# A change to a kernel

A Trainium2 kernel in raw Bass. Each change is traced through the code before it is run; then its result is given, and at the end why.

## The inputs

From the reference program:

~~~python
D_MODEL = 2048
BATCH = 1
SEQ = 256
DEPTH = 1
CHUNK = 64
D_MIX = D_MODEL
D_A = D_MIX // 2
D_B = D_MIX - D_A
GROUP_DIM = 64
N_GROUPS_A = D_A // GROUP_DIM
N_GROUPS_B = D_B // GROUP_DIM
CONV_A_WIDTH = 3
CONV_B_WIDTH = 31
D_IN = 3 * D_A + 2 * D_B
D_FF = 4 * D_MODEL
EPS = 1e-6
HEAD_DIM = 128
H_A = 4
H_B = 6
H_C = 6
N_HEADS = H_A + H_B + H_C
H_SOFT = H_B + H_C
MIX_WIDTH = N_HEADS * HEAD_DIM
N_BRANCH = 3
D_FF_2 = -(-(8 * D_MODEL) // (3 * 256)) * 256
Q_BLOCK = 128
MOBA_BLOCK = 256
MOBA_TOPK = 3
MOBA_Q_CHUNK = 32
DILATIONS = ((128, 1), (512, 4), (2048, 16))
BAND_BLOCK = 128
N_BUCKETS = 32
MAX_DISTANCE = 2048
RMS_EPS = 1e-6
NEG_INF = -1e30
_drawn_inputs = setup_inputs
def setup_inputs(seed=0):
    out = dict(first_inputs(seed))
    for name, value in second_inputs(seed + 1).items():
        if name != "x":
            out[name + "_2"] = value
    return out
def setup_inputs(seed=0):
    import zlib
    import numpy as np
    out = dict(_drawn_inputs(seed))
    spreads = {}
    factors = {'ln_b_gain': 5.358,
     'ln_b_bias': 6.458,
     'mix_post_gain': 3.519,
     'mlp_pre_gain': 4.043,
     'mlp_post_gain': 4.452,
     'g_mix_2': 8.0,
     'q_gain_2': 8.0,
     'k_gain_2': 8.0,
     'g_ffn_2': 6.31}
    for name, (base, spread) in spreads.items():
        noise = np.random.default_rng([zlib.crc32(name.encode()), seed]).standard_normal(out[name].shape)
        drawn = base * np.exp(spread * noise) if base else spread * noise
        out[name] = __import__('jax').numpy.asarray(drawn.astype(out[name].dtype))
    for name, factor in factors.items():
        out[name] = (out[name] * factor).astype(out[name].dtype)
    return out
~~~

## The kernel

This version passes the check below. Parts that the changes do not touch are left out, as marked.

~~~python
from contextlib import ExitStack
import concourse.bass as bass
import numpy as np
# ... lines 4 to 9 stand in the diff
P = 128
D = 2048
S = 256
TT = S // P
W = 512
NCH = D // W
RING = 4
KS = 2
KT = D // P
SPU = KT // KS
EPS = 1e-6
D_A = D // 2
K_A, K_B = 3, 31
# ... lines 23 to 27 left out
SUM_RING, ADD_RING = 4, 3
FF1 = 4 * D
FF2 = 5632
# ... lines 31 to 34 left out
LINE = 384
# ... lines 36 to 38 left out
G_QG, G_KG = 360, 372
ROWS = (112, 124, 124, 24)
U_IN, U_OUT, U_MLP, U_QK, U_V, U_G0, U_B0, U_J, U_OUT2, U_FF = 0, 10, 14, 46, 54, 58, 61, 64, 82, 86
G_IN, G_OUT, G_MLP, G_QK, G_V, G_G0, G_B0, G_J, G_OUT2, G_FF = 0, 80, 112, 368, 432, 464, 488, 496, 592, 624
# ... lines 43 to 51 stand in the diff
def build_program(nc, t):
    ctx = ExitStack()
    with ctx:
        base = -(-nc.sbuf_base // 32) * 32
        ctx.enter_context(nc.sbuf_tensor("arena", [P, 207 * 256], F32))
        def at(name, kb, shape, dt=F32):
            return nc.alloc_sbuf_tensor_at(name, shape, dt, offset=base + int(kb * 1024))
        def ps(name, shape):
            return ctx.enter_context(nc.psum_tensor(name, shape, F32))
        def sem(name):
            return ctx.enter_context(nc.semaphore(name))
        raw = at("raw", 0, [P, RING, KS, W])
        w_hi = at("w_hi", 16, [P, RING, KS, W], F32R)
        w_lo = at("w_lo", 32, [P, RING, KS, W], F32R)
        a_hi = at("a_hi", 48, [P, KT, S], F32R)
        a_lo = at("a_lo", 64, [P, KT, S], F32R)
        b_hi = at("b_hi", 80, [P, KT, S], F32R)
        b_lo = at("b_lo", 96, [P, KT, S], F32R)
# ... lines 70 to 76 left out
        wide = at("wide", 112, [P, TT, NCH, W])
        fold = at("fold", 124, [P, 4, S])
        vv = at("vv", 112, [P, TT, D])
        h = at("h", 128, [P, TT, NCH, W])
# ... lines 81 to 84 left out
        dg = at("dg", 170, [P, TT, P])
        yb = at("yb", 153.5, [P, CT, S])
        tap_sum = [at("tap_sum0", 88, [P, 4, S]), at("tap_sum1", 92, [P, 4, S]),
# ... lines 88 to 93 stand in the diff
        gain = at("gain", 176, [P, D])
# ... lines 95 to 100 stand in the diff
        tri = at("tri", 192.5, [P, P])
        x0 = at("x0", 193, [P, 3 * P])
        x1 = at("x1", 194.5, [P, 3 * P])
# ... lines 104 to 109 left out
        junk = at("junk", 203, [P, TT, W], mybir.dt.bfloat16)
        ssq = at("ssq", 205, [P, 6, TT, NCH])
        rs = at("rs", 205.25, [P, 6, TT])
        ms = at("ms", 205.375, [P, 6, TT])
        half = at("half", 205.5, [P, TT])
        lnv = at("lnv", 205.53125, [P, TT])
# ... lines 116 to 125 left out
        acc = ps("acc", [P, 2, TT, W])
        tp = ps("tp", [P, 2, W])
        sc = ps("sc", [P, W])
        po = ps("po", [P, W])
# ... lines 130 to 134 left out
        evacuated = sem("evacuated")
        turned = sem("turned")
        split_hi = sem("split_hi")
# ... lines 138 to 143 stand in the diff
        pre_in = sem("pre_in")
        rows_in = sem("rows_in")
        line_in = sem("line_in")
# ... lines 147 to 184 left out
        w_up = t["w_up"][0].rearrange("(k p) n -> p k n", p=P)
        w_down = t["w_down"][0].rearrange("(k p) n -> p k n", p=P)
# ... lines 187 to 189 left out
        w_gu = t["w_gu_2"][0].rearrange("(k p) n -> p k n", p=P)
        w_dn2 = t["w_down_2"][0].rearrange("(k p) n -> p k n", p=P)
# ... lines 192 to 227 left out
        def _(sp):
            def load(s, g, src):
                ring = s % RING
                if g is not None:
                    sp.wait_ge(lo_ready, g - RING + 1)
# ... lines 233 to 238 stand in the diff
                load(c, None, w_in[:, ks(c), IN_COLS[0]:IN_COLS[0] + W])
            small = ((16, "mlp_pre_gain", KT), (32, "g_mix_2", KT), (48, "g_ffn_2", KT),
                     (64, "conv_b_bias", CT), (72, "ln_b_gain", CT), (80, "ln_b_bias", CT),
                     (88, "conv_a_w", K_A * CT))
            for r0, name, n in small:
                src = t[name][0]
                src = (src.rearrange("(c p) -> c p", p=P) if len(src.shape) == 1
                       else src.rearrange("k (c p) -> (k c) p", p=P))
                sp.dma_start(rows[r0:r0 + n, 0, :], src).then_inc(rows_in, 16)
            taps = t["conv_b_w"][0].rearrange("k (c p) -> (k c) p", p=P)
            for i in range(2):
                sp.dma_start(rows[0:124, 1 + i, :], taps[124 * i:124 * (i + 1), :]).then_inc(rows_in, 16)
            sp.dma_start(rows[0:H_SOFT, 3, :], t["q_gain_2"][0]).then_inc(rows_in, 16)
            sp.dma_start(rows[H_SOFT:2 * H_SOFT, 3, :], t["k_gain_2"][0]).then_inc(rows_in, 16)
            sp.dma_start(onehot[:, :], t["onehot"]).then_inc(line_in, 16)
            sp.dma_start(lmask[:, :], t["lmask"]).then_inc(line_in, 16)
            sp.dma_start(relb[:, :], t["rel_bias_2"]).then_inc(line_in, 16)
            for u in range(10):
                for s in range(SPU):
                    g = G_IN + u * SPU + s
                    if g >= RING:
                        load(g, g, w_in[:, ks(s), IN_COLS[u]:IN_COLS[u] + W])
            with sp.Fori(0, NCH // 2) as j:
                src = w_out[:, :, bass.ds(sp.snap(j * (2 * W)), 2 * W)]
                for i in range(2 * SPU):
# ... lines 264 to 279 stand in the diff
                    load(s, G_QK + j * SPU + s, src[:, ks(s)])
            for b in range(3):
                for s in range(SPU):
                    g = G_G0 + b * SPU + s
                    load(g, g, w_in2[:, ks(s), (3 + b) * D:(3 + b) * D + W])
            for s in range(SPU):
                load(s, G_B0 + s, w_br[:, ks(s), 0:W])
            with sp.Fori(1, NCH) as j:
                g = G_J - 4 * SPU + j * (4 * SPU)
                col = sp.snap((j - 1) * W)
                for b in range(3):
                    src = w_in2[:, :, (3 + b) * D + W:(4 + b) * D][:, :, bass.ds(col, W)]
                    for s in range(SPU):
                        load(s, g + (b * SPU + s), src[:, ks(s)])
                src = w_br[:, :, W:][:, :, bass.ds(col, W)]
                for s in range(SPU):
                    load(s, g + (3 * SPU + s), src[:, ks(s)])
            with sp.Fori(0, NCH) as j:
# ... lines 298 to 316 stand in the diff
                    load(g, g, w_gu[:, ks(s), c0:c0 + W])
            for j in range(NCH):
                for s in range(6):
                    g = G_DN3 + 6 * j + s
                    load(g, g, w_dn2[:, 2 * KT + KS * s:2 * KT + KS * s + KS, j * W:(j + 1) * W])
            for j in range(NCH):
                sp.wait_ge(h_ready, 3 * NCH + j + 1)
                sp.dma_start(out_v[:, :, j], h[:, :, j]).then_inc(out_stored, 16)
            sp.wait_ge(out_stored, 16 * NCH)
        @block.tensor
        def _(pe):
            def slots(g0, u, s_from, s_to, hi, lo, split0=None, n=SPU, k0=0, ring0=0, pair=0):
                if s_from == 0 and not (isinstance(u, int) and u < 2):
                    pe.wait_ge(evacuated, u - 1)
                for s in range(s_from, s_to):
                    if split0 is not None:
                        pe.wait_ge(split_lo, split0 + s + 1)
                    pe.wait_ge(lo_ready, g0 + (s + 1))
                    ring = (ring0 + s) % RING
                    for k in range(KS):
                        kt = k0 + KS * s + k
                        for tk in range(TT):
                            out = acc[:, pair, tk, :]
                            xh, xl = (part[:, kt, tk * P:(tk + 1) * P] for part in (hi, lo))
                            wh, wl = w_hi[:, ring, k, :], w_lo[:, ring, k, :]
                            nc.tensor.matmul(out, xh, wl, start=s == 0 and k == 0, stop=False)
                            nc.tensor.matmul(out, xh, wh, start=False, stop=False)
                            mm = nc.tensor.matmul(out, xl, wh, start=False,
                                                  stop=s == n - 1 and k == KS - 1)
                    mm.then_inc(slot_used, 1)
            def turn(src, need, free=None, banks=turn_banks[0]):
                pe.wait_ge(*need)
                for g in range(2):
                    if free is not None:
                        pe.wait_ge(free[0], free[1] + g)
                    for k in range(2):
                        for tk in range(TT):
                            c = (2 * g + k) * P
                            tr = nc.tensor.transpose(
                                banks[g][:, (2 * k + tk) * P:(2 * k + tk + 1) * P],
                                src[:, tk, c:c + P], ident[:, :])
                    tr.then_inc(turned, 1)
# ... lines 359 to 366 left out
            nc.tensor.transpose(sc[:, 0:KT], rows[0:KT, 0, :], ident[0:KT, 0:KT]).then_inc(cols_T, 1)
# ... lines 368 to 373 left out
            for i, n in enumerate(ROWS):
                tr = nc.tensor.transpose(sc[:, start:start + n], rows[0:n, i, :], ident[0:n, 0:n])
                start += n
            tr.then_inc(cols_T, 1)
# ... lines 378 to 405 left out
            for tk in range(TT):
                mm = nc.tensor.matmul(po[:, tk:tk + 1], fold[:, 0, tk * P:(tk + 1) * P],
# ... lines 408 to 417 left out
            out_slots(1, RING, SPU)
            for j in range(2, NCH):
                out_slots(j, 0, RING)
# ... lines 421 to 445 stand in the diff
            turn_residual(G_QK, U_QK, [(h_ready, NCH + c + 1) for c in range(NCH)], S_N2)
            pe.wait_ge(split_lo, S_N2 + SPU)
            with pe.Fori(0, NCH) as i:
                for p_ in range(2):
                    g, u = G_QK + i * (2 * SPU) + p_ * SPU, U_QK + i * 2 + p_
                    slots(g, u, SPU - 2, SPU, a_hi, a_lo, pair=p_)
                    slots(g + SPU, u + 1, 0, SPU - 2, a_hi, a_lo, pair=p_ ^ 1)
                    turn(zz, (z_ready, i * 2 + (21 + p_)), (took, i * 4 + (K_QK + 2 * p_ - 1)))
# ... lines 454 to 457 left out
            def attend(n):
# ... lines 459 to 473 left out
                if 0 <= m < H_STICK:
# ... lines 475 to 481 left out
                    nc.tensor.matmul(after[:, S:S + P], tri[:, :], x2[:, S:S + P], start=True,
                                     stop=True).then_inc(turned, 1)
                elif H_STICK <= m < NH:
                    pe.wait_ge(att_dve, att_dve_at["prob", m])
                    for to, frm in ((0, S), (P, 0), (S, P)):
                        tr = nc.tensor.transpose(tp[:, m % 2, to:to + P], x2[:, frm:frm + P],
                                                 ident[:, :])
                    tr.then_inc(turned, 1)
                m = n - 2
                if m >= 0:
# ... lines 492 to 497 left out
                    pe.wait_ge(split_lo, S_O + m)
# ... lines 499 to 508 left out
            def branches(g, u, ring0, pair0):
                s0 = 0
                for b, n in enumerate(BR_SLOTS):
                    slots(g + s0, u + b, 0, n, b_hi, b_lo, n=n, k0=KS * s0, ring0=ring0 + s0,
                          pair=(pair0 + b) % 2)
                    s0 += n
            pe.wait_ge(split_lo, S_O + NH)
            branches(G_B0, U_B0, 0, U_B0 % 2)
            with pe.Fori(1, NCH) as j:
                g, u = G_J - 4 * SPU + j * (4 * SPU), U_J - 6 + j * 6
                for b in range(3):
# ... lines 520 to 522 left out
                    slots(g + b * SPU, u + b, 2, SPU, a_hi, a_lo, pair=b % 2)
                branches(g + 3 * SPU, u + 3, 0, 1)
            for j in range(NCH):
                split0 = S_M if j == 0 else None
                slots(G_OUT2 + j * SPU, U_OUT2 + j, 0, 2, m_hi, m_lo, split0=split0, pair=j % 2)
                if j == 0:
                    turn(zz, (z_ready, 32), (split_lo, S_M + 5))
                else:
                    turn(h[:, :, j - 1, :], (h_ready, 2 * NCH + j), (split_lo, S_N3 + 2 * j - 3))
                slots(G_OUT2 + j * SPU, U_OUT2 + j, 2, SPU, m_hi, m_lo, split0=split0, pair=j % 2)
            def ff_block(b, pairs, down_slots):
                g, u = G_FF + b * (3 * NCH * SPU), U_FF + b * (3 * NCH)
                z, sp_ = 32 + b * NCH, S_FF + b * (2 * NCH)
                for j in range(2 * pairs):
                    split0 = S_N3 if b == 0 and j == 0 else None
# ... lines 538 to 553 stand in the diff
            ff_block(2, 3, 6)
        @block.scalar
        def _(act):
            def ticks(g0, s_from, s_to, ring0=0):
                for s in range(s_from, s_to):
                    ring = (ring0 + s) % RING
                    if isinstance(g0, int):
                        act.wait_ge(landed[ring], 16 * ((g0 + s) // RING + 1))
                        if g0 + s >= RING:
                            act.wait_ge(slot_used, g0 + s - RING + 1)
                    else:
                        act.wait_ge(landed[ring], g0 * 4 + 16 * (s // RING + 1))
                        act.wait_ge(slot_used, g0 + (s - RING + 1))
                    nc.scalar.activation(w_hi[:, ring], raw[:, ring], ACT.Copy).then_inc(hi_ready, 1)
            def evacuate(pair, used, dst, n=None, func=ACT.Copy):
                act.wait_ge(slot_used, used)
                if n is None:
                    nc.scalar.activation(dst, acc[:, pair], func).then_inc(evacuated, 1)
                    return
                for tk in range(TT):
                    a_ = nc.scalar.activation(dst[:, tk], acc[:, pair, tk], func,
                                              scale=rs[:, n, tk:tk + 1])
                a_.then_inc(evacuated, 1)
            def split(turned0, dst, k0, gain0=None, banks=turn_banks[0]):
                for g in range(2):
                    act.wait_ge(turned, turned0 + (g + 1))
                    if gain0 is None:
                        nc.scalar.activation(dst[:, bass.ds(k0 + 2 * g, 2), :].rearrange(
                            "p k s -> p (k s)"), banks[g], ACT.Copy).then_inc(split_hi, 1)
                        continue
                    for k in range(2):
                        kt = k0 + 2 * g + k
                        a_ = nc.scalar.activation(dst[:, kt, :], banks[g][:, k * S:(k + 1) * S],
# ... lines 587 to 592 stand in the diff
                        act.wait_ge(squared, before + (tk - 1))
                    nc.scalar.activation(junk[:, tk], src[:, tk], ACT.Square,
                                         accum_out=ssq[:, n, tk, c:c + 1]).then_inc(squared, 1)
            pre = t["mix_pre_gain"][0].rearrange("(c p) -> c p", p=P)
            act.dma_start(rows[0:KT, 0, :], pre).then_inc(pre_in, 16)
            act.wait_ge(const_set, 1)
            nc.scalar.activation(den[:, :], half[:, :], ACT.Copy)
            act.wait_ge(cols_ok, 1)
            for c in range(NCH):
                split(T_X + 2 * c, a_hi, 4 * c, G_MIXPRE, turn_banks[c % 2])
# ... lines 603 to 605 left out
            def scale_taps():
                for i, (half_, k) in enumerate(SCALED):
                    act.wait_ge(took, 2 * half_ + 2)
                    p_ = i // 2
                    if i % 2 == 0:
                        dst = tap_sum[p_ % SUM_RING]
                        if p_ >= SUM_RING:
                            act.wait_ge(pair_added, p_ - SUM_RING + 1)
                    else:
                        dst = tap_add[p_ % ADD_RING]
# ... lines 616 to 626 left out
            def evacuate_in(u):
                if u == 0:
                    act.wait_ge(rs_ok, 1)
                if u in (2, 4, 6, 8):
                    act.wait_ge(z_ready, u // 2)
                gates = u in (1, 3)
                evacuate(u % 2, G_IN + (u + 1) * SPU, ev[:, u % 2], 0, ACT.Sigmoid if gates else ACT.Copy)
            def take_product(i):
                dst, pad, c0 = (gT, K_B - 1, 4 * i) if i < 2 else (cvT, K_A - 1, 4 * (i - 2))
                if i in (0, 2):
                    act.wait_ge(const_set, 1)
                for g in range(2):
                    act.wait_ge(turned, T_IN + 2 * i + g + 1)
                    nc.scalar.activation(dst[:, c0 + 2 * g:c0 + 2 * g + 2, pad:pad + S],
                                         tp[:, g, :].rearrange("p (c s) -> p c s", c=2),
                                         ACT.Copy).then_inc(took, 1)
            for u in range(10):
# ... lines 644 to 668 left out
                if u >= 8:
                    for g in range(2):
                        act.wait_ge(ya, 2 * (u - 8) + g + 1)
                        k0 = 4 * (u - 8) + 2 * g
                        nc.scalar.activation(b_hi[:, k0:k0 + 2, :], yt[:, g], ACT.Copy
                                             ).then_inc(split_hi, 1)
            ticks(G_OUT, RING + 1, RING + 2)
            for c in range(CT):
# ... lines 677 to 681 left out
                if c % 2:
                    act.wait_ge(ln_act, 2 + c + 1)
                    nc.scalar.activation(b_hi[:, CT + c - 1:CT + c + 1, :], yb[:, c - 1:c + 1, :],
                                         ACT.Copy).then_inc(split_hi, 1)
# ... lines 686 to 700 left out
            def residual(n, g, turned0, gain0, before):
                ticks(g, 3, 4)
                for c in range(NCH):
                    split(turned0 + 2 * c, a_hi, 4 * c, gain0, turn_banks[c % 2])
                    if c >= 2:
                        ticks(g, 2 * c, 2 * c + 2)
                for c in range(NCH):
                    squares(n, c, h[:, :, c], before + 2 * c)
# ... lines 709 to 725 stand in the diff
                    act.wait_ge(ev_read, b * NCH + (4 + j + 1))
                    squares(3, j, wide[:, :, j], b * (2 * NCH) + (24 + 2 * j))
            mlp_block(0)
            with act.Fori(1, FF1 // D - 1) as b:
                mlp_block(b)
            mlp_block(FF1 // D - 1, True)
            residual(4, G_QK, T_N2, G_MIX2, 56)
            with act.Fori(0, NCH) as i:
                for p_ in range(2):
# ... lines 735 to 737 left out
                    act.wait_ge(z_ready, i * 2 + (20 + p_))
                    evacuate(p_, g + SPU, ev[:, p_], 4)
                    ticks(g, SPU + RING, 2 * SPU)
                    for q in range(2):
                        act.wait_ge(turned, T_QK + 2 * p_ + q + 1 + i * 4)
# ... lines 743 to 748 left out
            def attend(n):
# ... lines 750 to 752 left out
                elif H_STICK < n <= NH:
                    act.wait_ge(turned, T_ATT + n)
# ... lines 755 to 757 left out
                if n >= 2:
                    act.wait_ge(valued, n - 1)
                    nc.scalar.activation(b_hi[:, n - 2, :], po[:, 0:S], ACT.Copy).then_inc(split_hi, 1)
# ... lines 761 to 789 left out
            def merge(g, mstep0, z0, pair0):
                s0 = 0
                for b, n in enumerate(BR_SLOTS):
                    ticks(g, RING + s0, RING + s0 + n)
                    s0 += n
                    act.wait_ge(z_ready, z0)
# ... lines 796 to 803 left out
            with act.Fori(1, NCH) as j:
                g = G_J - 4 * SPU + j * (4 * SPU)
                for b in range(3):
                    ticks(g, RING + b * SPU, RING + b * SPU + 2)
                    if b == 0:
                        split(T_M - 2 + j * 2, m_hi, j * 4 - 4)
                    ticks(g, RING + b * SPU + 2, RING + (b + 1) * SPU)
                    act.wait_ge(z_ready, j + 28)
                    evacuate(b % 2, g + (b + 1) * SPU, gate[:, b], 4, ACT.Sigmoid)
                merge(g + 3 * SPU, j * 4, j + 28, 1)
            for j in range(NCH):
                g = G_OUT2 + j * SPU
                ticks(g, RING, RING + 2)
                if j == 0:
                    split(T_M + 6, m_hi, 12)
                ticks(g, RING + 2, RING + SPU)
                act.wait_ge(z_ready, 32)
                if j > 1:
                    act.wait_ge(h_ready, 2 * NCH + j - 1)
                evacuate(j % 2, g + SPU, ev[:, j % 2])
# ... lines 824 to 844 stand in the diff
                        if last:
                            act.wait_ge(h_ready, 3 * NCH + j - 1)
                        else:
                            act.wait_ge(ev_read, r + (j - 1))
                    evacuate(j % 2, g + s0, ev[:, j % 2])
            with act.Fori(0, 2) as b:
# ... lines 851 to 853 left out
        def _(dve):
            def tick(g0, s, ring0=0):
                ring = (ring0 + s) % RING
                dve.wait_ge(hi_ready, g0 + (s + 1))
                nc.vector.tensor_tensor(w_lo[:, ring], raw[:, ring], w_hi[:, ring].bitcast(F32),
                                        ALU.subtract).then_inc(lo_ready, 1)
            def ticks(g0, s_from, s_to):
                for s in range(s_from, s_to):
                    tick(g0, s)
            def split(split0, hi, lo, k0, gain0=None, banks=turn_banks[0]):
                for g in range(2):
                    dve.wait_ge(split_hi, split0 + (g + 1))
                    if gain0 is None:
                        hi_, lo_ = (x[:, bass.ds(k0 + 2 * g, 2), :].rearrange("p k s -> p (k s)")
                                    for x in (hi, lo))
                        nc.vector.tensor_tensor(lo_, banks[g], hi_.bitcast(F32), ALU.subtract
                                                ).then_inc(split_lo, 1)
                        continue
                    for k in range(2):
                        kt = k0 + 2 * g + k
                        v = nc.vector.scalar_tensor_tensor(
                            lo[:, kt, :], banks[g][:, k * S:(k + 1) * S],
# ... lines 876 to 881 stand in the diff
                dve.wait_ge(ssum, 2 * n + 1)
                nc.vector.tensor_scalar(ms[:, n, :], ms[:, n, :], 1.0 / D, EPS, ALU.mult, ALU.add
                                        ).then_inc(ssum, 1)
            nc.vector.memset(qkg[:, :], 1.0).then_inc(step0, 1)
            dve.wait_ge(cols_T, 1)
            nc.vector.tensor_copy(cols[:, 0:KT], sc[:, 0:KT]).then_inc(cols_ok, 1)
            dve.wait_ge(cols_ok, 1)
            for c in range(NCH):
                split(S_X + 2 * c, a_hi, a_lo, 4 * c, G_MIXPRE, turn_banks[c % 2])
# ... lines 891 to 959 left out
            def in_gated(u):
                dve.wait_ge(evacuated, u + 1)
                if u > 1:
                    dve.wait_ge(turned, T_IN + u - 1)
                nc.vector.tensor_tensor(zz[:, :, :], ev[:, 0], ev[:, 1], ALU.mult
                                        ).then_inc(z_ready, 1)
            for u in range(10):
                for s in range(0 if u else RING, SPU):
# ... lines 968 to 976 left out
                    if u == 9 and s == 6:
                        dve.wait_ge(ln_pe, 1)
                        for half_ in range(2):
                            over_channels(half_, sc[:, 0:S], ALU.subtract).then_inc(ln_dve, 1)
# ... lines 981 to 988 left out
                if u == 0:
                    dve.wait_ge(cols_T, 2)
                    nc.vector.tensor_copy(cols[:, KT:3 * P], sc[:, KT:3 * P]).then_inc(cols_ok, 1)
# ... lines 992 to 1000 left out
                if u >= 8:
                    for g in range(2):
                        dve.wait_ge(turned, T_IN + u + (u - 8) + g + 1)
                        c0 = 4 * (u - 8) + 2 * g
                        if g == 0:
                            dve.wait_ge(conv3, 4 * K_A * (u - 7))
                        if u == 9:
                            dve.wait_ge(split_lo, S_YA + g + 1)
                        nc.vector.tensor_tensor(
                            yt[:, g], tp[:, g, :].rearrange("p (c s) -> p c s", c=2),
                            conva[:, c0:c0 + 2, :], ALU.mult).then_inc(ya, 1)
# ... lines 1012 to 1015 left out
                    for g in range(2):
                        c0 = 4 * (u - 8) + 2 * g
                        dve.wait_ge(split_hi, S_YA + 2 * (u - 8) + g + 1)
                        nc.vector.tensor_tensor(b_lo[:, c0:c0 + 2, :], yt[:, g],
                                                b_hi[:, c0:c0 + 2, :].bitcast(F32), ALU.subtract
                                                ).then_inc(split_lo, 1)
# ... lines 1022 to 1031 left out
            for c in range(0, CT, 2):
                dve.wait_ge(split_hi, S_YB + c // 2 + 1)
                nc.vector.tensor_tensor(b_lo[:, CT + c:CT + c + 2, :], yb[:, c:c + 2, :],
                                        b_hi[:, CT + c:CT + c + 2, :].bitcast(F32), ALU.subtract
                                        ).then_inc(split_lo, 1)
# ... lines 1037 to 1053 left out
            def residual(n, g, split0, gain0, gain_too):
                dve.wait_ge(rs_ok, n + 1)
                for c in range(NCH + 1):
                    if c < NCH:
                        if gain_too:
                            dve.wait_ge(qstep, c + 1)
                        for tk in range(TT):
                            v = nc.vector.scalar_tensor_tensor(h[:, tk, c], wide[:, tk, c],
                                                               rs[:, n, tk:tk + 1], h[:, tk, c],
# ... lines 1063 to 1066 left out
                    if c:
                        split(split0 + 2 * c - 2, a_hi, a_lo, 4 * c - 4, gain0,
# ... lines 1069 to 1073 left out
            mean_square(1, 16)
            dve.wait_ge(ev_read, NCH)
            residual(1, G_MLP, S_N1, G_MLPPRE, False)
# ... lines 1077 to 1095 stand in the diff
                    dve.wait_ge(evacuated, u + (NCH + j + 1))
                    dve.wait_ge(squared, b * (2 * NCH) + (18 + 2 * j))
                    nc.vector.tensor_tensor(wide[:, :, j], wide[:, :, j], ev[:, j % 2], ALU.add
                                            ).then_inc(ev_read, 1)
            mlp_block(0)
            with dve.Fori(1, FF1 // D - 1) as b:
                mlp_block(b)
            dve.wait_ge(gain2_in, 16)
            mlp_block(FF1 // D - 1, True)
# ... lines 1105 to 1107 left out
            with dve.Fori(0, NCH) as i:
                for p_ in range(2):
# ... lines 1110 to 1112 left out
                    dve.wait_ge(turned, T_QK + 2 * p_ + i * 4)
# ... lines 1114 to 1124 left out
                    nc.vector.tensor_tensor(heads, ev[:, p_].rearrange("p t (g d) -> p (t g) d", d=P),
                                            qrs[:, :].unsqueeze(2).to_broadcast([P, 8, P]), ALU.mult
                                            ).then_inc(z_ready, 1)
                    ticks(g, SPU + RING + 1, 2 * SPU)
            def attend(n):
# ... lines 1130 to 1136 left out
                if 1 <= n <= H_STICK:
                    dve.wait_ge(turned, T_ATT + n)
                    step(nc.vector.tensor_tensor(x0[:, :], x1[:, :], tp[:, (n - 1) % 2, 0:3 * P],
                                                 ALU.add))
                if n >= 2:
                    dve.wait_ge(split_hi, S_O + n - 1)
                    nc.vector.tensor_tensor(b_lo[:, n - 2, :], po[:, 0:S],
                                            b_hi[:, n - 2, :].bitcast(F32), ALU.subtract
                                            ).then_inc(split_lo, 1)
# ... lines 1146 to 1166 left out
                elif n < NH:
# ... lines 1168 to 1190 left out
                    dve.wait_ge(turned, T_ATT + n)
# ... lines 1192 to 1199 left out
            def merge(g, u, mstep0, pair0):
                s0 = 0
                for b, n in enumerate(BR_SLOTS):
# ... lines 1203 to 1213 left out
                    v.then_inc(*((z_ready, 1) if b == 2 else (mstep, 1)))
            dve.wait_ge(gated, 3)
            merge(G_B0, U_B0, 0, U_B0 % 2)
            with dve.Fori(1, NCH) as j:
                g, u = G_J - 4 * SPU + j * (4 * SPU), U_J - 6 + j * 6
                for b in range(3):
                    ticks(g, RING + b * SPU, RING + b * SPU + 2)
                    if b == 0:
                        split(S_M - 2 + j * 2, m_hi, m_lo, j * 4 - 4)
                    ticks(g, RING + b * SPU + 2, RING + (b + 1) * SPU)
                merge(g + 3 * SPU, u + 3, j * 4, 1)
            for j in range(NCH):
                g = G_OUT2 + j * SPU
                ticks(g, RING, RING + 2)
                if j == 0:
                    split(S_M + 6, m_hi, m_lo, 12)
                ticks(g, RING + 2, RING + SPU)
                dve.wait_ge(evacuated, U_OUT2 + j + 1)
                nc.vector.tensor_tensor(h[:, :, j], h[:, :, j], ev[:, j % 2], ALU.add
                                        ).then_inc(h_ready, 1)
# ... lines 1234 to 1255 stand in the diff
                        dve.wait_ge(folded, j + 1)
                        nc.vector.tensor_tensor(h[:, :, j], h[:, :, j], ev[:, j % 2], ALU.add
                                                ).then_inc(h_ready, 1)
# ... lines 1259 to 1262 left out
            with dve.Fori(0, 2) as b:
# ... lines 1264 to 1266 left out
        def _(pool):
# ... lines 1268 to 1296 left out
            for m in range(H_SOFT):
                pool.wait_ge(evacuated, U_MLP + m + 2)
# ... lines 1299 to 1310 left out
            pool.wait_ge(turned, T_ATT)
# ... lines 1312 to 1315 left out
            for m in range(H_SOFT):
                if m >= 2:
                    pool.wait_ge(att_dve, att_dve_at["logits", H_STICK + m - 2])
                src = bass.AP(t["skew_dram"].tensor, m * P * LINE + P - 1, [[LINE - 1, P], [1, S]])
                pool.dma_start(bias[:, m % 2, :], src).then_inc(bias_in[m % 2], 16)
# ... lines 1321 to 1343 left out
def kernel(**inputs):
# ... lines 1345 to 1355 left out
    args["skew_dram"] = nc.dram_tensor("skew_dram", (H_SOFT, P, LINE), F32, kind="Internal").ap()
# ... lines 1357 to 1359 left out
~~~

## The check

Each version is built for the chip and then run in the instruction-level simulator with its race detector on. The run must end, and the outputs must be finite and agree with the reference within bounds. A version can fail by a data race, a semaphore race, a deadlock, NaN or inf, wrong values, a read of memory that it has not written, or a refusal by the build. The simulator fills memory that was never written with NaN and refuses most reads of bytes that still belong to an earlier tile.

## Change 1, to the kernel above

~~~diff
--- before.py
+++ after.py
@@ -4,6 +4,7 @@
 from concourse import mybir
 F32 = mybir.dt.float32
 F32R = mybir.dt.float32r
+U16 = mybir.dt.uint16
 ACT = mybir.ActivationFunctionType
 ALU = mybir.AluOpType
 AX = mybir.AxisListType
@@ -43,9 +44,10 @@
 G_FF3 = G_FF + 192
 G_DN3 = G_FF3 + 48
 G_END = G_DN3 + 24
-T_X, T_IN, T_N1, T_MLP, T_N2, T_QK, T_ATT, T_M, T_N3, T_FF = 0, 8, 20, 28, 60, 68, 84, 100, 108, 116
+T_X, T_IN, T_N1, T_N2, T_QK, T_ATT, T_M, T_N3, T_FF = 0, 8, 20, 28, 36, 52, 68, 76, 84
 S_X, S_YA, S_YB, S_N1, S_MLP, S_N2, S_O, S_M, S_N3, S_FF = 0, 8, 12, 16, 24, 56, 64, 80, 88, 96
 K_QK, K_ATT = 8, 24
+X_MLP, X_FF = 0, 16
 IN_COLS = [3 * D_A, 4 * D_A, 3 * D_A + W, 4 * D_A + W, D_A, 2 * D_A, D_A + W, 2 * D_A + W, 0, W]
 ATT_SLOTS = (7, 11, 15, 18, 22, 25, 27, 30, 32, 35, 37, 39, 42, 44, 47, 49, 52, 54)
 BR_SLOTS = (H_STICK // KS, H_BLOCK // KS, H_DIL // KS)
@@ -88,6 +90,10 @@
                    at("tap_sum2", 104, [P, 4, S]), at("tap_sum3", 108, [P, 4, S])]
         tap_add = [at("tap_add0", 124, [P, 4, S]), at("tap_add1", 171, [P, 4, S]),
                    at("tap_add2", 184, [P, 4, S])]
+        planes = at("planes", 144, [P, TT, 2, W], U16)
+        planesT = at("planesT", 148, [P, 2, 4, S], U16)
+        joined = at("joined", 152, [P, 4, S])
+        joined16 = at("joined16", 152, [P, 4 * S, 2], U16)
         qkT = at("qkT", 144, [P, 2 * NH, S])
         m_hi = at("m_hi", 144, [P, KT, S], F32R)
         m_lo = at("m_lo", 160, [P, KT, S], F32R)
@@ -95,6 +101,7 @@
         gate = at("gate", 176, [P, 3, TT, W])
         ev = at("ev", 188, [P, 2, TT, W])
         zz = at("zz", 196, [P, TT, W])
+        zz16 = at("zz16", 196, [P, TT, W, 2], U16)
         bias = at("bias", 188, [P, 2, S])
         cnt = at("cnt", 190, [P, 3 * P])
         past = at("past", 191.5, [P, S])
@@ -138,6 +145,9 @@
         split_lo = sem("split_lo")
         took = sem("took")
         z_ready = sem("z_ready")
+        planes_ready = sem("planes_ready")
+        planes_turned = sem("planes_turned")
+        join_done = sem("join_done")
         ev_read = sem("ev_read")
         x_in = [sem(f"x_in{c}") for c in range(NCH)]
         ident_in = sem("ident_in")
@@ -233,6 +243,13 @@
                 sp.dma_start(raw[:, ring, 0:src.shape[1]], src).then_inc(landed[ring], 16)
             def ks(s):
                 return slice(KS * s, KS * s + KS)
+            def turn_planes(n):
+                for tk in range(TT):
+                    sp.wait_ge(planes_ready, 2 * n + tk + 1)
+                    sp.dma_start(
+                        planesT.rearrange("p t k s -> p (t k) s")[:, :, tk * P:(tk + 1) * P],
+                        planes[:, tk].rearrange("p t c -> p (t c)"), transpose=True
+                    ).then_inc(planes_turned, 16)
             sp.dma_start(ident[:, :], t["ident"]).then_inc(ident_in, 16)
             for c in range(NCH):
                 sp.dma_start(h[:, :, c], x_v[:, :, c]).then_inc(x_in[c], 16)
@@ -264,16 +281,16 @@
                     part, unit, s = i // SPU, i // RING % 2, i % RING
                     load(i, G_OUT + j * (2 * SPU) + i,
                          src[:, ks(part * RING + s), unit * W:(unit + 1) * W])
-            with sp.Fori(0, FF1 // D) as b:
+            for b in range(FF1 // D):
                 g = G_MLP + b * (2 * NCH * SPU)
-                up = w_up[:, :, bass.ds(sp.snap(b * D), D)]
-                down = w_down[:, bass.ds(sp.snap(b * KT), KT)]
-                for j in range(NCH):
+                for v in range(2 * NCH):
+                    if 0 <= v - 2 < NCH:
+                        turn_planes(X_MLP + b * NCH + v - 2)
                     for s in range(SPU):
-                        load(s, g + (j * SPU + s), up[:, ks(s), j * W:(j + 1) * W])
-                for j in range(NCH):
-                    for s in range(SPU):
-                        load(s, g + ((NCH + j) * SPU + s), down[:, ks(s), j * W:(j + 1) * W])
+                        c0 = v % NCH * W
+                        src = (w_up[:, ks(s), b * D + c0:b * D + c0 + W] if v < NCH
+                               else w_down[:, b * KT + KS * s:b * KT + KS * s + KS, c0:c0 + W])
+                        load(s, g + v * SPU + s, src)
             with sp.Fori(0, 3 * NCH) as j:
                 src = w_in2[:, :, bass.ds(sp.snap(j * W), W)]
                 for s in range(SPU):
@@ -298,19 +315,22 @@
                 src = w_out2[:, :, bass.ds(sp.snap(j * W), W)]
                 for s in range(SPU):
                     load(s, G_OUT2 + j * SPU + s, src[:, ks(s)])
-            with sp.Fori(0, 2) as b:
+            for b in range(2):
                 g = G_FF + b * (3 * NCH * SPU)
-                col = sp.snap(b * D)
-                halves = [w_gu[:, :, i * FF2:(i + 1) * FF2][:, :, bass.ds(col, D)] for i in range(2)]
-                down = w_dn2[:, bass.ds(sp.snap(b * KT), KT)]
-                for j in range(2 * NCH):
+                for v in range(3 * NCH):
+                    if v % 2 and 3 <= v < 2 * NCH + 3:
+                        turn_planes(X_FF + b * NCH + (v - 3) // 2)
                     for s in range(SPU):
-                        c0 = (j // 2) * W
-                        load(s, g + (j * SPU + s), halves[j % 2][:, ks(s), c0:c0 + W])
-                for j in range(NCH):
-                    for s in range(SPU):
-                        load(s, g + ((2 * NCH + j) * SPU + s), down[:, ks(s), j * W:(j + 1) * W])
+                        if v < 2 * NCH:
+                            c0 = v % 2 * FF2 + b * D + v // 2 * W
+                            src = w_gu[:, ks(s), c0:c0 + W]
+                        else:
+                            c0 = (v - 2 * NCH) * W
+                            src = w_dn2[:, b * KT + KS * s:b * KT + KS * s + KS, c0:c0 + W]
+                        load(s, g + v * SPU + s, src)
             for j in range(6):
+                if j in (3, 5):
+                    turn_planes(X_FF + 2 * NCH + (j - 3) // 2)
                 for s in range(SPU):
                     g = G_FF3 + j * SPU + s
                     c0 = 2 * D + (j // 2) * W + (j % 2) * FF2
@@ -421,25 +441,19 @@
             for j in range(2, NCH):
                 out_slots(j, RING, SPU)
             def mlp_block(b, chunks_too):
-                g, u, z, sp_ = (G_MLP + b * (2 * NCH * SPU), U_MLP + b * (2 * NCH), 4 + b * NCH,
-                                S_MLP + b * (2 * NCH))
+                g, u, sp_ = (G_MLP + b * (2 * NCH * SPU), U_MLP + b * (2 * NCH),
+                             S_MLP + b * (2 * NCH))
                 for j in range(NCH):
                     gj = g + j * SPU
                     if chunks_too and j == 0:
                         turn_residual(gj, u, [(h_ready, c + 1) for c in range(NCH)], S_N1)
                         slots(gj, u, SPU - 2, SPU, a_hi, a_lo, split0=S_N1)
                         continue
-                    slots(gj, u + j, 0, 2, a_hi, a_lo, pair=j % 2)
-                    if j:
-                        turn(zz, (z_ready, z + j), (split_lo, sp_ + 2 * j - 3))
-                    slots(gj, u + j, 2, SPU, a_hi, a_lo, pair=j % 2)
+                    slots(gj, u + j, 0, SPU, a_hi, a_lo, pair=j % 2)
                 for j in range(NCH):
                     gj = g + (NCH + j) * SPU
                     split0 = sp_ if j == 0 else None
-                    slots(gj, u + (NCH + j), 0, 2, b_hi, b_lo, split0=split0, pair=j % 2)
-                    if j == 0:
-                        turn(zz, (z_ready, z + NCH), (split_lo, sp_ + 2 * NCH - 3))
-                    slots(gj, u + (NCH + j), 2, SPU, b_hi, b_lo, split0=split0, pair=j % 2)
+                    slots(gj, u + (NCH + j), 0, SPU, b_hi, b_lo, split0=split0, pair=j % 2)
             mlp_block(0, True)
             with pe.Fori(1, FF1 // D) as b:
                 mlp_block(b, False)
@@ -538,16 +552,14 @@
                     slots(g + j * SPU, u + j, 0, 2, a_hi, a_lo, split0=split0, pair=j % 2)
                     if split0 is not None:
                         turn(h[:, :, 3, :], (h_ready, 3 * NCH), (split_lo, S_N3 + 5))
-                    elif j and j % 2 == 0:
-                        turn(zz, (z_ready, z + j // 2), (split_lo, sp_ + j - 3))
                     slots(g + j * SPU, u + j, 2, SPU, a_hi, a_lo, split0=split0, pair=j % 2)
                 gd, ud = g + 2 * pairs * SPU, u + 2 * pairs
                 for j in range(NCH):
                     split0 = sp_ if j == 0 else None
                     kw = dict(split0=split0, n=down_slots, pair=j % 2, ring0=j * down_slots)
                     slots(gd + j * down_slots, ud + j, 0, 2, b_hi, b_lo, **kw)
-                    if j == 0:
-                        turn(zz, (z_ready, z + pairs), (split_lo, sp_ + 2 * pairs - 3))
+                    if j == 0 and b == 2:
+                        turn(zz, (z_ready, z + pairs))
                     slots(gd + j * down_slots, ud + j, 2, down_slots, b_hi, b_lo, **kw)
             ff_block(0, NCH, SPU)
             ff_block(1, NCH, SPU)
@@ -587,6 +599,19 @@
                                                   ACT.Copy,
                                                   scale=cols[:, gain0 + kt:gain0 + kt + 1])
                     a_.then_inc(split_hi, 1)
+            def join_planes(n, lo_done, dst, k0):
+                act.wait_ge(planes_turned, 32 * (n + 1))
+                act.wait_ge(split_lo, lo_done)
+                for q in range(2):
+                    nc.scalar.activation(
+                        joined16[:, q * W:(q + 1) * W, :].rearrange("p s t -> p t s"),
+                        planesT[:, :, 2 * q:2 * q + 2, :].rearrange("p t k s -> p t (k s)"),
+                        ACT.Copy).then_inc(join_done, 1)
+                for q in range(2):
+                    act.wait_ge(join_done, 2 * n + q + 1)
+                    nc.scalar.activation(dst[:, k0 + 2 * q:k0 + 2 * q + 2, :],
+                                         joined[:, 2 * q:2 * q + 2, :], ACT.Copy
+                                         ).then_inc(split_hi, 1)
             def squares(n, c, src, before):
                 for tk in range(TT):
                     if not (isinstance(before, int) and before + tk < 2):
@@ -709,17 +734,22 @@
             residual(2, G_MLP, T_N1, G_MLPPRE, 16)
             def mlp_block(b, last=False):
                 g = G_MLP + b * (2 * NCH * SPU)
+                def unit_ticks(v, s_from, s_to):
+                    if 1 <= v <= NCH:
+                        ticks(g, RING + v * SPU, RING + v * SPU + 3)
+                        join_planes(X_MLP + b * NCH + (v - 1), S_MLP + b * (2 * NCH) + 2 * (v - 1),
+                                    b_hi, 4 * (v - 1))
+                        s_from = 3
+                    ticks(g, RING + v * SPU + s_from, RING + v * SPU + s_to)
                 for j in range(NCH):
                     first = isinstance(b, int) and b + j == 0
-                    ticks(g, RING + j * SPU + (RING if first else 0), RING + (j + 1) * SPU)
+                    unit_ticks(j, RING if first else 0, SPU)
                     act.wait_ge(rs_ok, 3)
                     act.wait_ge(z_ready, b * NCH + (4 + j))
                     act.wait_ge(ev_read, b * NCH + 4)
                     evacuate(j % 2, g + (j + 1) * SPU, ev[:, j % 2], 2)
-                    split(T_MLP + b * (2 * NCH) + 2 * j, b_hi, 4 * j)
                 for j in range(NCH):
-                    ticks(g, RING + (NCH + j) * SPU,
-                          RING + (NCH + j + 1) * SPU - (last and j == NCH - 1))
+                    unit_ticks(NCH + j, 0, SPU - (last and j == NCH - 1))
                     act.wait_ge(z_ready, b * NCH + 8)
                     act.wait_ge(ev_read, b * NCH + (4 + j))
                     evacuate(j % 2, g + (NCH + j + 1) * SPU, ev[:, j % 2])
@@ -824,21 +854,31 @@
                 split(T_N3 + 2 * j, a_hi, 4 * j, G_FFN2)
                 squares(5, j, h[:, :, j], 64 + 2 * j)
             def ff_block(g, b, pairs, down_slots, last):
-                z, r, tr = 32 + b * NCH, 4 + 16 + b * NCH, T_FF + b * (2 * NCH)
+                z, r = 32 + b * NCH, 4 + 16 + b * NCH
+                def join(n):
+                    join_planes(X_FF + b * NCH + n, S_FF + b * (2 * NCH) + 2 * n, b_hi, 4 * n)
                 for j in range(2 * pairs):
-                    ticks(g, RING + j * SPU, RING + (j + 1) * SPU)
+                    ticks(g, RING + j * SPU, RING + j * SPU + 3)
+                    if j and j % 2 == 0:
+                        join(j // 2 - 1)
+                    ticks(g, RING + j * SPU + 3, RING + (j + 1) * SPU)
                     act.wait_ge(rs_ok, 6)
                     if j % 2 == 0:
                         act.wait_ge(z_ready, z + j // 2)
                         act.wait_ge(ev_read, r)
                     evacuate(j % 2, g + (j + 1) * SPU, ev[:, j % 2], 5,
                              ACT.Copy if j % 2 else ACT.Silu)
-                    if j % 2:
-                        split(tr + (j - 1), b_hi, 2 * (j - 1))
+                if last:
+                    split(T_FF, b_hi, 4 * (pairs - 1))
                 s0 = 2 * pairs * SPU
                 for j in range(NCH):
                     hi_ = RING + s0 + down_slots - (RING if last and j == NCH - 1 else 0)
-                    ticks(g, RING + s0, hi_)
+                    if j == 0 and not last:
+                        ticks(g, RING + s0, RING + s0 + 3)
+                        join(pairs - 1)
+                        ticks(g, RING + s0 + 3, hi_)
+                    else:
+                        ticks(g, RING + s0, hi_)
                     s0 += down_slots
                     act.wait_ge(z_ready, z + pairs)
                     if j > 1:
@@ -876,6 +916,18 @@
                             cols[:, gain0 + kt:gain0 + kt + 1], hi[:, kt, :].bitcast(F32),
                             ALU.mult, ALU.subtract)
                     v.then_inc(split_lo, 1)
+            def part_planes(n, z):
+                dve.wait_ge(z_ready, z)
+                for tk in range(TT):
+                    nc.vector.tensor_copy(planes[:, tk], zz16[:, tk].rearrange("p c t -> p t c")
+                                          ).then_inc(planes_ready, 1)
+            def split_joined(split0, hi, lo, k0):
+                for q in range(2):
+                    dve.wait_ge(split_hi, split0 + (q + 1))
+                    nc.vector.tensor_tensor(lo[:, k0 + 2 * q:k0 + 2 * q + 2, :],
+                                            joined[:, 2 * q:2 * q + 2, :],
+                                            hi[:, k0 + 2 * q:k0 + 2 * q + 2, :].bitcast(F32),
+                                            ALU.subtract).then_inc(split_lo, 1)
             def mean_square(n, count):
                 dve.wait_ge(squared, count)
                 nc.vector.reduce_sum(ms[:, n, :], ssq[:, n], AX.X).then_inc(ssum, 1)
@@ -1077,19 +1129,27 @@
             mean_square(2, 24)
             def mlp_block(b, last=False):
                 g, u = G_MLP + b * (2 * NCH * SPU), U_MLP + b * (2 * NCH)
+                def unit_ticks(v, s_from, s_to):
+                    if 1 <= v <= NCH:
+                        ticks(g, RING + v * SPU, RING + v * SPU + 3)
+                        split_joined(S_MLP + b * (2 * NCH) + 2 * (v - 1), b_hi, b_lo, 4 * (v - 1))
+                        s_from = 3
+                    ticks(g, RING + v * SPU + s_from, RING + v * SPU + s_to)
                 for j in range(NCH):
                     first = isinstance(b, int) and b + j == 0
-                    ticks(g, RING + j * SPU + (RING if first else 0), RING + (j + 1) * SPU)
+                    unit_ticks(j, RING if first else 0, SPU)
                     dve.wait_ge(evacuated, u + (j + 1))
-                    dve.wait_ge(turned, T_MLP + b * (2 * NCH) + 2 * j)
+                    if first:
+                        dve.wait_ge(turned, T_N1)
+                    else:
+                        dve.wait_ge(planes_ready, 2 * X_MLP + b * (2 * NCH) + 2 * j)
                     nc.vector.scalar_tensor_tensor(zz[:, :, :], ev[:, j % 2], 0.0, ev[:, j % 2],
                                                    ALU.max, ALU.mult).then_inc(z_ready, 1)
-                    split(S_MLP + b * (2 * NCH) + 2 * j, b_hi, b_lo, 4 * j)
+                    part_planes(X_MLP + b * NCH + j, b * NCH + (4 + j + 1))
                 if isinstance(b, int) and b == 0:
                     dve.wait_ge(wide_zero, 1)
                 for j in range(NCH):
-                    ticks(g, RING + (NCH + j) * SPU,
-                          RING + (NCH + j + 1) * SPU - (last and j == NCH - 1))
+                    unit_ticks(NCH + j, 0, SPU - (last and j == NCH - 1))
                     if last and j:
                         dve.wait_ge(squared, b * (2 * NCH) + (24 + 2 * j))
                         gained(j - 1)
@@ -1234,22 +1294,35 @@
                 split(S_N3 + 2 * j, a_hi, a_lo, 4 * j, G_FFN2)
             mean_square(5, 72)
             def ff_block(g, u, b, pairs, down_slots, last):
+                def lo_of(n):
+                    split_joined(S_FF + b * (2 * NCH) + 2 * n, b_hi, b_lo, 4 * n)
                 for j in range(2 * pairs):
-                    ticks(g, RING + j * SPU, RING + (j + 1) * SPU)
+                    ticks(g, RING + j * SPU, RING + j * SPU + 3)
+                    if j and j % 2 == 0:
+                        lo_of(j // 2 - 1)
+                    ticks(g, RING + j * SPU + 3, RING + (j + 1) * SPU)
                     if last and 1 <= j <= NCH:
                         nc.vector.tensor_tensor(h[:, :, j - 1], h[:, :, j - 1], wide[:, :, j - 1],
                                                 ALU.add).then_inc(folded, 1)
                     if j % 2 == 0:
                         continue
                     dve.wait_ge(evacuated, u + (j + 1))
-                    dve.wait_ge(turned, T_FF + b * (2 * NCH) + (j - 1))
+                    dve.wait_ge(planes_ready, 2 * X_FF + b * (2 * NCH) + (j - 1))
                     nc.vector.tensor_tensor(zz[:, :, :], ev[:, 0], ev[:, 1], ALU.mult
                                             ).then_inc(z_ready, 1)
-                    split(S_FF + b * (2 * NCH) + (j - 1), b_hi, b_lo, 2 * (j - 1))
+                    if last and j == 2 * pairs - 1:
+                        split(S_FF + b * (2 * NCH) + (j - 1), b_hi, b_lo, 2 * (j - 1))
+                    else:
+                        part_planes(X_FF + b * NCH + j // 2, b * NCH + (32 + j // 2 + 1))
                 s0 = 2 * pairs * SPU
                 for j in range(NCH):
-                    ticks(g, RING + s0,
-                          RING + s0 + down_slots - (RING if last and j == NCH - 1 else 0))
+                    hi_ = RING + s0 + down_slots - (RING if last and j == NCH - 1 else 0)
+                    if j == 0 and not last:
+                        ticks(g, RING + s0, RING + s0 + 3)
+                        lo_of(pairs - 1)
+                        ticks(g, RING + s0 + 3, hi_)
+                    else:
+                        ticks(g, RING + s0, hi_)
                     s0 += down_slots
                     dve.wait_ge(evacuated, u + (2 * pairs + j + 1))
                     if last:
~~~

### Trace

1. Hunks in diff order.
 - Adds U16.
 - Offsets: T_MLP is dropped, later T_ bases fall, and X_MLP=0 and X_FF=16 are added.
 - Buffers: planes, planesT, joined/joined16, and zz16 as an alias of zz.
 - Semaphores: planes_ready, planes_turned, join_done.
 - SP: turn_planes. The MLP and FF load loops become Python loops with transposes inserted.
 - PE: the zz turns go from the MLP and FF, except the one in the down part of ff_block(2).
 - ACT: join_planes replaces split in the MLP and FF.
 - DVE: part_planes and split_joined replace split, and the zz guard changes semaphore.

2. Turn counts. Each `turn` adds 2. The removed MLP turns number 4 blocks × 4 × 2 = 32. Old T_N2 60, T_QK 68, T_ATT 84, T_M 100, T_N3 108 and T_FF 116 become 28, 36, 52, 68, 76 and 84, each lower by 32. T_N1 + 8 = 28 = T_N2. The split bases stay, because join and split_joined still add 2 per unit.

3. Space. planes is 2·2·512·2 = 4096 B, at 144–148. planesT is 2·4·256·2 = 4096 B, at 148–152. joined is 4·256·4 = 4096 B, at 152–156, and joined16 [1024, 2] U16 is the same 4096 B. h ends at 144, wide ends at 128, and gain starts at 176. The printed tenants are yb (153.5), qkT and m_hi. yb feeds b_hi/b_lo for the OUT matmuls, which finish before the MLP. qkT is filled after the MLP. m_hi is read by PE until OUT2 ends, and the first FF write of planes follows `dve.wait_ge(evacuated, u + (j + 1))`. Lines 81 to 84 and 104 to 109 are left out, so tenants declared there cannot be checked.

4. Data path. zz16 is [P, TT, W, 2]. `zz16[:, tk].rearrange("p c t -> p t c")` gives [P, 2, 512], the shape of planes[:, tk]. A uint16 value is below 2^24, so the fp32 datapath of the Vector engine carries it exactly. The DMA source is [128, 1024] with column t·512 + ch. Block index t·4 + ch//128 matches `"p t k s -> p (t k) s"`, and columns tk·128.. hold that half's tokens. For q, planesT[:, :, 2q:2q+2, :] becomes [P, 2, 512] with index k·256+s. joined16[:, q·512:..] transposed is [P, 2, 512] over the same index, with t innermost in memory. So the halves rejoin as the original fp32 word, and joined[:, 2q:2q+2, :] is the right pair of k tiles. ScalarE also computes in fp32, so its uint16 copies are exact.

5. Legality of the transpose. The Trainium skill's DMA page ("DMA: Bandwidth & Descriptors") wants HWDGE, a 2-byte dtype, an SBUF destination, partitions a multiple of 16 and 32-byte alignment. Issued from SP, U16, 128 partitions; destination offsets are 256 B steps from an aligned base. That page also warns of two transposing streams in flight. Every printed transposing DMA is on SP, one stream.

6. Do the two DMAs sharing planes_turned race? ACT waits only `32 * (n + 1)`, the full total of both DMAs of n and all earlier ones. DMA n+1 needs planes_ready 2(n+1)+1, which DVE raises only after split_joined(n), hence after ACT passed the wait for n. No later DMA can fill an earlier count.

7. Overwrite of planes. part_planes(j=1) writes planes. Before it, unit_ticks(1) runs split_joined(0), whose wait on split_hi follows ACT's wait planes_turned ≥ 32, so the DMA reads are done. For block b, j=0, the prior join is n=3 at v=4 of the previous block. FF: part_planes at j=3 follows lo_of(0) at j=2, and block 1's first follows lo_of(3) in block 0's down part. Closed.

8. Overwrite of planesT. SP issues n+1 after planes_ready of n+1, which by step 7 follows split_hi of n. ACT raises split_hi after waiting join_done 2n+1 and 2n+2, which cover both reads of planesT.

9. Overwrite of joined. ACT waits split_lo at lo_done, which is S_MLP + 8b + 2n. For n=0, b=0 that is 24, all N1 splits. For n=1 it is 26, both DVE reads of joined(0). FF n=0 gives 96, all N3 splits. join_done for FF b=0, n=0 is 2·16+1 = 33, and 16 MLP joins gave 32. In ff_block(2), n = 24 and 25.

10. zz guard. DVE now waits its own planes_ready 2j+8b before rewriting zz, which is completion of both copies reading it. For b=0, j=0 it waits turned 20, the end of the T_IN turns, those of zz among them (8 + 12). The old 28 also covered N1 turns, which read h. In ff_block(2), j=5 waits 32+16+4 = 52, which equals 2·26.

11. Could SP deadlock in the MLP? At v=2 it waits for planes 0, made after unit 0 is evacuated. DVE's ticks by then reach slot 11, and SP has loaded through slot 15 before stopping, given lo_ready for slot 11. DVE at v=1 ticks 12, 13, 14, all loaded, then waits for the join. The last load before the stop, slot 15, needs slot 11 ticked, done in unit 0. So turn_planes(0) is reached. At v=5 (n=3) the last load before is slot 39, needing slot 35, ticked in unit 3. Closed.

12. PE against join 3. ACT at v=4 ticks 36, 37, 38, needing PE slots 32, 33, 34 used. Those need split_lo sp_+1..3, from joins 0 and 1, done. Join 3 then gives sp_+8 for s=7.

13. FF. SP turns at v=3, 5, 7, 9 for n=0..3; join n sits at j=2n+2 after three ticks. The last load before v=3 is slot 23, needing slot 19, ticked in unit 1. n=3: before v=9 the last load is slot 71, needing slot 67, ticked in j=7. ACT's 68..70 need PE slots 64..66, hence split_lo sp_+3, present. Block 2: turns at j=3, 5, joins at j=2, 4. Same spacing.

14. Remaining PE turn in block 2. It follows down slots 0 and 1 (48, 49 within the block), whose ticks run through 51 at j=5. Its free wait is gone. The printed earlier reader of the default banks is the N3 split, complete at split_lo S_N3+8, which PE waited for in `split0 = S_N3` at b=0. ACT reads split(T_FF) with two turns, and DVE waits split_hi S_FF+16+4+1, matching 2 joins before it.

15. b_hi/b_lo reuse. join(0) of a block comes after that block's unit 0 is evacuated, so PE has finished the previous down units. DVE likewise waits evacuated u+1 first.

16. Weight slices. `v % NCH * W`, `b * KT + KS * s` and `v % 2 * FF2 + b * D + v // 2 * W` give the old columns and rows. `32 * (n + 1)` and `2 * n` put an integer left of a loop value. The Trainium skill does not say how that builds; it is residual doubt, with the 3-D destination form of the transpose.

17. Forecast. No printed ordering, count or shape fails. The riskiest access is the DMA reading planes while DVE rewrites them, closed by `act.wait_ge(planes_turned, 32 * (n + 1))` through `dve.wait_ge(split_hi, split0 + (q + 1))`. What remains is builder acceptance and left-out tenants of 144–156 KiB. A pass is expected.

Verdict before the run: it passes the check (chance of passing: 77 in 100).

### Result

The version read memory that it had not written, or went out of bounds.

~~~text
RuntimeError: Attempt to read data for sbuf tensor zz16_91 (id: 49) accessed memory that's potentially conflicting with
  - zz_90 (line 60, 
~~~

## Trying a fix

The message, cut after "line 60,", says a read through zz16_91 met bytes conflicting with zz_90. DVE writes those bytes as `zz[:, :, :]`; `part_planes` then reads `zz16[:, tk]`. Both names are declared at 196 KiB, but `at` makes them separate tensors, and the bytes still belong to zz. The change's `zz16` declaration and read set this off; waiting on `z_ready` orders them but cannot alter ownership. The same slip follows in `join_planes`: it writes `joined16`, then ACT and `split_joined` read `joined`, both at 152 KiB. A repair must keep one tensor for writing and reading, with 16-bit views taken by `bitcast`: per token half, 512 words become 1024 halves; per joined half, likewise. Changing the views leaves every address, count and wait as it was.

~~~diff
--- before.py
+++ after.py
@@ -94,5 +94,4 @@
         planesT = at("planesT", 148, [P, 2, 4, S], U16)
         joined = at("joined", 152, [P, 4, S])
-        joined16 = at("joined16", 152, [P, 4 * S, 2], U16)
         qkT = at("qkT", 144, [P, 2 * NH, S])
         m_hi = at("m_hi", 144, [P, KT, S], F32R)
@@ -102,5 +101,4 @@
         ev = at("ev", 188, [P, 2, TT, W])
         zz = at("zz", 196, [P, TT, W])
-        zz16 = at("zz16", 196, [P, TT, W, 2], U16)
         bias = at("bias", 188, [P, 2, S])
         cnt = at("cnt", 190, [P, 3 * P])
@@ -605,5 +603,6 @@
                 for q in range(2):
                     nc.scalar.activation(
-                        joined16[:, q * W:(q + 1) * W, :].rearrange("p s t -> p t s"),
+                        joined[:, 2 * q:2 * q + 2, :].rearrange("p k s -> p (k s)").bitcast(
+                            U16).rearrange("p (s t) -> p t s", t=2),
                         planesT[:, :, 2 * q:2 * q + 2, :].rearrange("p t k s -> p t (k s)"),
                         ACT.Copy).then_inc(join_done, 1)
@@ -920,6 +919,7 @@
                 dve.wait_ge(z_ready, z)
                 for tk in range(TT):
-                    nc.vector.tensor_copy(planes[:, tk], zz16[:, tk].rearrange("p c t -> p t c")
-                                          ).then_inc(planes_ready, 1)
+                    nc.vector.tensor_copy(
+                        planes[:, tk], zz[:, tk].bitcast(U16).rearrange("p (c t) -> p t c", t=2)
+                    ).then_inc(planes_ready, 1)
             def split_joined(split0, hi, lo, k0):
                 for q in range(2):
~~~

Reads and writes of each buffer now name zz or joined alone, so neither ownership conflict remains. The new risk is `bitcast` from 4-byte to 2-byte elements: printed uses keep the width, and the patch relies on the last dimension doubling to 1024. The three-dimensional transpose destination has also not yet been shown to give the expected block order, and a left-out wait may hide a second fault. These weigh moderately; a pass is more likely than not. Chance of passing: 66 in 100.

The patched version passed the check.

The pass confirms that both views, taken with `bitcast` on `zz` and `joined`, satisfy the check. The `joined` hunk was not tested alone, and no run shows `joined16` refused. The patched version reads and writes the same bytes in the same order as before, so it quiets the name-based refusal and corrects no data; it was not run on a chip. It gives up no part of the change.

## Why change 1 failed

What decides the case is that the simulator ties bytes to the tensor that wrote them, not to the address alone. This comes from the message and the stated check; it is not a chip rule from a skill page. Before the change, these bytes of the product were written and read under one name. The waits on z_ready and join_done already order the accesses, and a chip holds no tensor names.

The trace in hindsight. Step 4 went wrong. From "zz16 is [P, TT, W, 2]" it checked shapes and values, and never asked under which name the bytes had been written. Step 1 had even called zz16 "an alias of zz". The printed code has no write to `zz16`. Step 4 made the same assumption for `joined16` and `joined`, where "the halves rejoin as the original fp32 word" is true of the bytes but says nothing of the names. The printed code also showed a way to change dtype on the tensor itself, as in `w_hi[:, ring].bitcast(F32)`, though there the width stays the same.

Step 17 named the DMA on planes as the riskiest access. The first new read of the changed path, `zz16`, was riskier. Its list of what remains, "builder acceptance and left-out tenants of 144–156 KiB", left out the second names, so its forecast of a pass was false. Step 16's doubts about `32 * (n + 1)` and the 3-D transpose destination did not come true: the patched version keeps both and passes.

To carry over. When a change adds a second tensor at an existing tensor's offset to view its bytes, check that every read uses the name under which the bytes were last written; this simulator refused the aliased read and accepted a `bitcast` of the owner.
